# A change to a kernel

A Trainium2 kernel in Tile. Each change is traced through the code before it is run; then its result is given, and at the end why.

## The inputs

From the reference program:

~~~python
D_MODEL = 1024
BATCH = 1
SEQ = 256
DEPTH = 2
N_MIXERS = 2
CONV_WIDTH = 3
ATTN_GROUPS = ((128, 1), (512, 4), (2048, 16))
N_GROUPS = len(ATTN_GROUPS)
HEADS_PER_GROUP = 5
HEAD_DIM = 64
ATTN_WIDTH = N_GROUPS * HEADS_PER_GROUP * HEAD_DIM
ROPE_THETA = 10000.0
D_FF = 2816
N_EXPERTS = 8
TOP_K = 2
D_FF_EXPERT = 2816
RMS_EPS = 1e-6
N_EVEN = (DEPTH + 1) // 2
N_ODD = DEPTH // 2
kernel_name = "hybrid_conv_dilated_attn_moe_adaln"
_drawn_inputs = setup_inputs
def setup_inputs(seed: int = 0) -> dict:
    key = jax.random.key(seed)
    ks = jax.random.split(key, 20)
    D, F, FE, E = D_MODEL, D_FF, D_FF_EXPERT, N_EXPERTS
    def w(k, shape, fan_in, scale=1.0):
        return jax.random.normal(k, shape, jnp.float32) * (scale * fan_in ** -0.5)
    offsets = jax.random.randint(ks[2], (BATCH, 1), 0, 1024, dtype=jnp.int32)
    return {
        "x": jax.random.normal(ks[0], (BATCH, SEQ, D), jnp.float32),
        "c": jax.random.normal(ks[1], (BATCH, D), jnp.float32),
        "positions": offsets + jnp.arange(SEQ, dtype=jnp.int32)[None, :],
        "mod_w": w(ks[3], (DEPTH, 2, D, 3 * D), D, 0.5),
        "mod_b": 0.02 * jax.random.normal(ks[4], (DEPTH, 2, 3 * D), jnp.float32),
        "norm_g": 1.0 + 0.05 * jax.random.normal(ks[5], (DEPTH, 2, D), jnp.float32),
        "conv_w_in": w(ks[6], (N_EVEN, D, 3 * D), D),
        "conv_w": w(ks[7], (N_EVEN, CONV_WIDTH, D), CONV_WIDTH),
        "conv_w_out": w(ks[8], (N_EVEN, D, D), D),
        "ffn_w_gate": w(ks[9], (N_EVEN, D, F), D),
        "ffn_w_up": w(ks[10], (N_EVEN, D, F), D),
        "ffn_w_down": w(ks[11], (N_EVEN, F, D), F),
        "attn_w_qkv": w(ks[12], (N_ODD, D, 3 * ATTN_WIDTH), D),
        "attn_w_o": w(ks[13], (N_ODD, ATTN_WIDTH, D), ATTN_WIDTH),
        "router_w": w(ks[14], (N_ODD, D, E), D),
        "moe_w_gate": w(ks[15], (N_ODD, E, D, FE), D),
        "moe_w_up": w(ks[16], (N_ODD, E, D, FE), D),
        "moe_w_down": w(ks[17], (N_ODD, E, FE, D), FE),
        "final_g": 1.0 + 0.05 * jax.random.normal(ks[18], (D,), jnp.float32),
    }
def setup_inputs(seed=0):
    import zlib
    import numpy as np
    out = dict(_drawn_inputs(seed))
    spreads = {}
    factors = {}
    for name, (base, spread) in spreads.items():
        noise = np.random.default_rng([zlib.crc32(name.encode()), seed]).standard_normal(out[name].shape)
        drawn = base * np.exp(spread * noise) if base else spread * noise
        out[name] = __import__('jax').numpy.asarray(drawn.astype(out[name].dtype))
    for name, factor in factors.items():
        out[name] = (out[name] * factor).astype(out[name].dtype)
    return out
~~~

## The kernel

This version passes the check below. Parts that the changes do not touch are left out, as marked.

~~~python
from collections import deque
from contextlib import ExitStack
import numpy as np
import concourse.bass as bass
import concourse.tile as tile
from concourse import mybir
from concourse._compat import with_exitstack
F32 = mybir.dt.float32
F32R = mybir.dt.float32r
BF16 = mybir.dt.bfloat16
I32 = mybir.dt.int32
AF = mybir.ActivationFunctionType
OP = mybir.AluOpType
AX = mybir.AxisListType
P = 128
D = 1024
S = 256
NT = S // P
KT = D // P
FF = 2816
NE = 8
NH = 15
HPG = 5
HD = 64
AW = NH * HD
EPS = 1e-6
PIECES = [(c, min(512, FF - c)) for c in range(0, FF, 512)]
LAST = [(0, 512, [(k, min(4, 22 - k)) for k in range(0, 22, 4)]),
        (512, 256, [(0, 8), (8, 8), (16, 6)]),
        (768, 256, [(0, 8), (8, 8), (16, 4), (20, 2)])]
MAGIC = 12582912.0
BIG = 1.0e30
N_RAW = 5
N_SPLIT = 3
def turn_pieces():
    whole = int("28BE60DB9391054A7F09D5F47D4D377036D8A5664F10E4107F9458EAF7AEF158", 16)
    bits = [(whole >> (256 - 2 - 12 * (j + 1))) & 0xFFF for j in range(4)]
    return [float(np.float32(b * 2.0 ** (-2 - 12 * (j + 1)))) for j, b in enumerate(bits)]
@with_exitstack
def trunk_kernel(ctx: ExitStack, tc: tile.TileContext, a, out):
    nc = tc.nc
    ve, sc, pe, gp = nc.vector, nc.scalar, nc.tensor, nc.gpsimd
    cst = ctx.enter_context(tc.tile_pool(name="cst", bufs=1))
    pers = ctx.enter_context(tc.tile_pool(name="pers", bufs=1))
    ring = ctx.enter_context(tc.tile_pool(name="ring", bufs=2 * N_SPLIT))
    psum = ctx.enter_context(tc.tile_pool(name="psum", bufs=1, space=bass.MemoryType.PSUM))
    ctx.enter_context(tc.manual_schedule())
    def f32(ap):
        return ap.bitcast(F32)
    def mm_tile():
        return psum.tile([P, 1024], F32, name="mm", tag="mm", bufs=3)
    def tp_tile():
        return psum.tile([P, 512], F32, name="tp", tag="tp", bufs=2)
    def mm(o, l, r, start, stop):
        pe.matmul(o, l, r, start=start, stop=stop, skip_group_check=True)
    conv = ExitStack()
    early = conv.enter_context(tc.tile_pool(name="conv", bufs=1))
    cin = cst.tile([P, KT], F32, name="cin")
    nc.sync.dma_start(cin, a["c"].rearrange("b (p k) -> (b p) k", p=P))
    x = pers.tile([P, NT, D], F32, name="x")
    x_in = a["x"].rearrange("b (i p) d -> p (b i) d", p=P)
    cw_rows = cst.tile([24, P], F32, name="cw_rows")
    pos_i = cst.tile([P, NT], I32, name="pos_i")
    inv_f = cst.tile([P, 32], F32, name="inv_f")
    dif = cst.tile([P, P], F32, name="dif")
    gp.iota(dif, pattern=[[1, P]], base=0, channel_multiplier=-1, allow_small_or_imprecise_dtypes=True)
    ones = cst.tile([P, P], F32, name="ones")
    gp.memset(ones, 1.0)
    eps = cst.tile([P, 1], F32, name="eps")
    gp.memset(eps, 4 * EPS)
    ident = cst.tile([P, P], F32, name="ident")
    ve.tensor_scalar(ident, dif, 0.0, None, op0=OP.is_equal)
    csil = cst.tile([P, KT], F32, name="csil")
    sc.activation(csil, cin, AF.Silu)
    cb = early.tile([P, KT, 32], F32, name="cb")
    ve.tensor_copy(cb, csil[:, :, None].to_broadcast([P, KT, 32]))
    pick = [early.tile([P, P], F32, name=f"pick{n}") for n in range(2)]
    for n in range(2):
        gp.memset(pick[n], 0.0)
        for r in (64 * n, 64 * n + 32):
            gp.memset(pick[n][r:r + 1], 1.0)
    warm = cst.tile([P, 1], F32, name="warm")
    sc.activation(warm, eps, AF.Sqrt)
    class Unit:
        def __init__(self, half):
            self.half = half
            self.tiles = []
        def at(self, c0, cw, n=P):
            h, c0 = divmod(c0, self.half)
            assert c0 + cw <= self.half
            return tuple(t[:n, c0:c0 + cw] for t in self.tiles[h])
    class Stream:
        def __init__(self):
            self.items = deque()
            self.ready = deque()
            self.held = deque()
            self.slots = deque()
            for n in range(N_RAW):
                self.add_slot(f"raw{n}", lambda n=n: ring.tile([P, 2048], F32, name="raw", tag=f"raw{n}", bufs=1))
            self.late = deque()
            self.wait = False
        def add_slot(self, tag, make, once=False):
            self.slots.append((tag, make, once))
        def add_w(self, load, half, parts):
            self.items.append(("w", load, (half, parts)))
        def add_m(self, load, use):
            self.items.append(("m", load, use))
        def add_p(self, load, use):
            self.items.append(("p", load, use))
        def add_stop(self):
            self.items.append(("stop", None, None))
        def go(self):
            assert self.items[0][0] == "stop"
            self.items.popleft()
        def step(self, lo=True):
            kind, load, more = self.items.popleft()
            tag, make, once = self.slots.popleft()
            if not once:
                self.add_slot(tag, make)
            while any(callable(u) and u.tag == tag for u in self.ready):
                self.use_next()
            raw = make()
            load(raw)
            if kind == "m":
                self.late += more(raw)
                if lo:
                    self.finish()
                return
            if kind == "p":
                def use():
                    more(raw)
                use.tag = tag
                self.ready.append(use)
                return
            half, parts = more
            u = Unit(half)
            self.ready.append(u)
            for n, c0, c1 in parts:
                hi = ring.tile([P, 1024], F32R, name="whi", tag="whi")
                lo_ = ring.tile([P, 1024], F32R, name="wlo", tag="wlo")
                u.tiles.append((hi, lo_))
                sc.activation(hi[:n, :c1 - c0], raw[:n, c0:c1], AF.Copy)
                self.late.append(lambda lo_=lo_[:n, :c1 - c0], raw=raw[:n, c0:c1], hi=hi[:n, :c1 - c0]:
                                 ve.tensor_sub(lo_, raw, f32(hi)))
            if lo and not self.wait:
                self.finish()
        def finish(self, most=99):
            while self.late and most > 0:
                most -= 1
                self.late.popleft()()
        def use_next(self):
            for n, u in enumerate(self.ready):
                if callable(u):
                    del self.ready[n]
                    u()
                    return
        def room(self):
            if not self.items or self.items[0][0] == "stop":
                return False
            kind, _, more = self.items[0]
            n = len(more[1]) if kind == "w" else 0 if kind == "p" else 2
            return n + sum(len(u.tiles) for q in (self.ready, self.held) for u in q if not callable(u)) <= 2 * N_SPLIT
        def topup(self, most=99):
            n = len(self.ready)
            while self.room() and len(self.ready) - n < most:
                self.step()
        def get(self, most=99):
            while True:
                while not self.ready:
                    self.step()
                u = self.ready.popleft()
                if not callable(u):
                    break
                u()
            self.held.append(u)
            self.topup(most)
            return u
        def done(self, most=99):
            self.held.popleft()
            self.topup(most)
    st = Stream()
    def add_unit(w, k0, nk, c0, cw):
        def load(raw):
            nc.sync.dma_start(raw[:, :nk * cw].rearrange("p (k n) -> p k n", k=nk),
                              w[k0 * P:(k0 + nk) * P, c0:c0 + cw].rearrange("(k p) n -> p k n", p=P))
        n = nk * cw
        half = n // 2 if n > 1024 else n
        st.add_w(load, half, [(P, c, c + half) for c in range(0, n, half)])
    def add_row(acc, w, k):
        ve.scalar_tensor_tensor(acc, w, csil[:, k:k + 1], acc, op0=OP.mult, op1=OP.add)
    class Mod:
        def __init__(self, n):
            self.l, self.j = divmod(n, 2)
            self.w = a["mod_w"][self.l, self.j].rearrange("(p k) n -> p k n", p=P)
            self.b = a["mod_b"][self.l, self.j]
        def start_pe(self, pool, cols, dma=gp):
            self.acc = pool.tile([P, 512], F32, name="macc", bufs=2)
            self.summed = False
            gp.memset(self.acc, 0.0)
            for n, c0 in enumerate(cols):
                dma.dma_start(self.acc[64 * n:64 * n + 1], self.b[c0:c0 + 512].rearrange("(o n) -> o n", o=1))
        def add_pe(self, cols, q):
            def load(raw):
                for n, c0 in enumerate(cols):
                    nc.sync.dma_start(raw.rearrange("p (k s n) -> p k s n", k=2, s=2)[:, :, n, :],
                                      self.w[:, 2 * q:2 * q + 2, c0:c0 + 512])
            def use(raw):
                if q == 0:
                    self.sums = tp_tile()
                r = raw.rearrange("p (k s n) -> p k s n", k=2, s=2)
                for kk in range(2):
                    for n in range(2):
                        g = 32 * (2 * n + kk)
                        mm(self.sums[g:g + 32], cb[:, 2 * q + kk], r[:, kk, n], q == 0, q == 3)
                if q == 3:
                    ve.tensor_add(self.acc, self.acc, self.sums)
                    self.summed = True
            st.add_p(load, use)
        def start_ab(self):
            self.acc_ab = pers.tile([P, 2, 2, 512], F32, name="acc_ab")
            gp.memset(self.acc_ab, 0.0)
            for n in range(2):
                gp.dma_start(self.acc_ab[0:1, :, n], self.b[n * D:(n + 1) * D].rearrange("(o h n) -> o h n", o=1, h=2))
        def start_rows(self, dma=gp):
            self.A, self.B = (lambda t: (t[:, 0], t[:, 1]))(pers.tile([P, 2, D], F32, name="rows"))
            dma.dma_start(self.A[0:1], a["norm_g"][self.l, self.j].rearrange("(o n) -> o n", o=1))
            self.gb = pers.tile([P, D], F32, name="gb")
            gp.partition_broadcast(self.gb, self.A[0:1], channels=P)
        def start_g(self):
            self.acc_g = pers.tile([P, D], F32, name="acc_g")
            gp.memset(self.acc_g, 0.0)
            gp.dma_start(self.acc_g[0:1], self.b[2 * D:3 * D].rearrange("(o n) -> o n", o=1))
        def add_ab(self, h, q):
            def load(raw):
                for s in range(2):
                    c0 = s * D + h * 512
                    nc.sync.dma_start(raw.rearrange("p (k s n) -> p k s n", k=2, s=2)[:, :, s, :],
                                      self.w[:, 2 * q:2 * q + 2, c0:c0 + 512])
            def use(raw):
                r = raw.rearrange("p (k s n) -> p k s n", k=2, s=2)
                return [lambda kk=kk: add_row(self.acc_ab[:, h], r[:, kk], 2 * q + kk) for kk in range(2)]
            st.add_m(load, use)
        def add_g(self, q):
            def load(raw):
                nc.sync.dma_start(raw.rearrange("p (k n) -> p k n", k=2),
                                  self.w[:, 2 * q:2 * q + 2, 2 * D:3 * D])
            def use(raw):
                r = raw.rearrange("p (k n) -> p k n", k=2)
                return [lambda kk=kk: add_row(self.acc_g, r[:, kk], 2 * q + kk) for kk in range(2)]
            st.add_m(load, use)
        summed = False
        def rows_ab(self, h):
            c = slice(h * 512, h * 512 + 512)
            p1, p0 = tp_tile(), tp_tile()
            if self.summed:
                mm(p1, pick[1], self.acc, True, True)
                mm(p0, pick[0], self.acc, True, True)
            else:
                mm(p1, ones, self.acc_ab[:, h, 1], True, True)
                mm(p0, ones, self.acc_ab[:, h, 0], True, True)
            sc.activation(self.B[:, c], p0, AF.Copy)
            ve.scalar_tensor_tensor(self.A[:, c], p1, 1.0, self.gb[:, c], op0=OP.add, op1=OP.mult)
            self.summed = False
        def rows_g(self, hs=(0, 1)):
            if hs[0] == 0:
                self.G = pers.tile([P, D], F32, name="rowG")
            for h in hs:
                c = slice(h * 512, h * 512 + 512)
                p0 = tp_tile()
                mm(p0, ones, self.acc_g[:, c], True, True)
                sc.activation(self.G[:, c], p0, AF.Copy)
    mods = [Mod(s) for s in range(4)]
    def plan(units, extra):
        n, m, k = len(units), len(extra), 0
        for i, u in enumerate(units):
            u()
            while k < m and k * n < (i + 1) * m:
                extra[k]()
                k += 1
    def unit(*args):
        return lambda: add_unit(*args)
    def mod_ab(n, hs):
        return [lambda h=h, q=q: mods[n].add_ab(h, q) for h in hs for q in range(4)]
    def mod_g(n):
        return [lambda q=q: mods[n].add_g(q) for q in range(4)]
    w_in, w_out = a["conv_w_in"][0], a["conv_w_out"][0]
    COLS = (D, 2 * D, 0)
    def mod_pe(n, *cols):
        return [lambda q=q: mods[n].add_pe(cols, q) for q in range(4)]
    def in_order(*units):
        for u in units:
            u()
    def in_unit(n, kh, col):
        return unit(w_in, 4 * kh, 4, COLS[n] + 512 * col, 512)
# ... lines 295 to 298 left out
    ws = [in_unit(n, 1, 0) for n in range(3)] + [in_unit(n, kh, 1) for n in range(3) for kh in range(2)]
    more = mod_ab(1, (0,)) + mod_g(0)
    for w in ws:
        in_order(w, *more[:1])
        more = more[1:]
    for q in range(4):
        add_unit(w_out, 2 * q, 2, 0, D)
    def swiglu_units(wg, wu):
        us = []
        for c0, cw in PIECES:
            for w in (wg, wu):
                nk = 2048 // cw
                us += [unit(w, k0, nk, c0, cw) for k0 in range(0, KT, nk)]
        return us
    def ffn_order(us):
        return [us[0], us[2], us[1], us[3]] + us[4:]
    def down_units(wd):
        return [unit(wd, 2 * q, 2, 0, D) for q in range(FF // 256)]
# ... lines 317 to 325 left out
    QKV = [(AW, 512), (AW + 512, 448), (0, 512), (512, 448), (2 * AW, 512), (2 * AW + 512, 448)]
# ... lines 327 to 331 left out
    in_order(*os[:2], *late_g[:2], os[2])
    def load_last(raw):
        nc.sync.dma_start(raw[:, :D], w_o[6 * P:7 * P, :])
        nc.sync.dma_start(raw[:HD, D:], w_o[7 * P:AW, :])
    st.add_w(load_last, D, [(P, 0, D), (HD, D, 2 * D)])
    in_order(*late_g[2:])
    for e in range(NE):
        units = swiglu_units(a["moe_w_gate"][0, e], a["moe_w_up"][0, e])
        if e < NE - 1:
            units += down_units(a["moe_w_down"][0, e])
        else:
            units += [unit(a["moe_w_down"][0, e], k, nk, c0, cw) for c0, cw, ks in LAST for k, nk in ks]
        for u in units:
            u()
    ss = {}
    def square_sum(i, h):
        if h == 0:
            ss[i] = pers.tile([P, 2], F32, name="ss", bufs=4)
        scr = pers.tile([P, 512], F32, name="scr", tag="rtmp", bufs=2)
        sc.activation(scr, x[:, i, h * 512:h * 512 + 512], AF.Square, accum_out=ss[i][:, h:h + 1])
    def rstd_of(i):
        v = pers.tile([P, 1], F32, name="var", bufs=2)
        ve.tensor_scalar(v, ss[i][:, 0:1], ss[i][:, 1:2], 1.0 / D, op0=OP.add, op1=OP.mult)
        r = pers.tile([P, 1], F32, name="rms", bufs=2)
        sc.activation(r, v, AF.Sqrt, bias=eps, scale=4.0)
        ve.tensor_scalar(v, v, EPS, -4.0, op0=OP.add, op1=OP.mult)
        ve.reciprocal(r, r)
        t = pers.tile([P, 1], F32, name="nwt", bufs=2)
        ve.scalar_tensor_tensor(t, r, v, r, op0=OP.mult, op1=OP.mult)
        y = pers.tile([P, 1], F32, name="rstd", bufs=4)
        ve.scalar_tensor_tensor(y, t, 3.0, r, op0=OP.add, op1=OP.mult)
        return y
    def modulated(i, rstd, mod, hs, h=None):
        if h is None:
            h = pers.tile([P, D], F32, name="h", tag="h", bufs=2)
        c = slice(hs[0] * 512, hs[-1] * 512 + 512)
        ve.scalar_tensor_tensor(h[:, c], x[:, i, c], rstd, mod.A[:, c], op0=OP.mult, op1=OP.mult)
        ve.tensor_add(h[:, c], h[:, c], mod.B[:, c])
        return h
    def split_to(hi, lo, src):
        sc.activation(hi, src, AF.Copy)
        ve.tensor_sub(lo, src, f32(hi))
    def transposed(h, i, q, hT):
        p = tp_tile().rearrange("p (k t) -> p k t", k=4)
        for k in range(4):
            pe.transpose(p[:, k], h[:, (4 * q + k) * P:(4 * q + k + 1) * P], ident)
        split_to(hT[0][:, 4 * q:4 * q + 4, i * P:(i + 1) * P], hT[1][:, 4 * q:4 * q + 4, i * P:(i + 1) * P], p)
    def new_hT():
        return (pers.tile([P, KT, S], F32R, name="hTh"), pers.tile([P, KT, S], F32R, name="hTl"))
    def residual(i, h, po, mod, squares=True):
        c = slice(h * 512, h * 512 + 512)
        tmp = pers.tile([P, 512], F32, name="rtmp", tag="rtmp", bufs=2)
        ve.tensor_mul(tmp, po, mod.G[:, c])
        ve.tensor_add(x[:, i, c], x[:, i, c], tmp)
        if squares:
            square_sum(i, h)
    def wide(po, u, xT, k0, nk, cw, first, last):
        for kk in range(nk):
            k = k0 + kk
            for f in range(cw // P):
                o = po[:, f * S:(f + 1) * S]
                hi, lo = u.at(kk * cw + f * P, P)
                mm(o, hi, xT[0][:, k], first and kk == 0 and f % 2 == 0, False)
                mm(o, hi, xT[1][:, k], False, False)
                mm(o, lo, xT[0][:, k], False, last and kk == nk - 1)
    def rows(po, u, xs, first, last, cols=(0, 512)):
        n = len(xs)
        for kk, (xh, xl) in enumerate(xs):
            r = xh.shape[0]
            for c0 in cols:
                wh, wl = u.at(kk * D + c0, 512, r)
                o = po[c0 // 512]
                mm(o, xh, wh, first and kk == 0, False)
                mm(o, xh, wl, False, False)
                mm(o, xl, wh, False, last and kk == n - 1)
    def out_proj(n_units, act, after, ahead, mid, tail=N_SPLIT, start=None, each=lambda q: None, between=None):
        first, second, both = mm_tile(), mm_tile(), mm_tile()
        po = [[both[:, :512], first[:, :512]], [second[:, :512], both[:, 512:]]]
        for q in range(0, n_units - tail, 2):
            us = [st.get() for _ in range(min(2, n_units - tail - q))]
            for i in range(NT):
                if q == 0 and i == 1 and between is not None:
                    between()
                for n, u in enumerate(us):
                    rows(po[i], u, act(q + n, i), q + n == 0, False)
                    if i == NT - 1:
                        if start is not None and q + n == n_units - tail - 1:
                            start()
                        st.done()
# ... lines 421 to 423 left out
        for h in range(2):
            for u, q in zip(us, qs):
                rows(po[0], u, act(q, 0), q == 0, q == n_units - 1, (512 * h,))
            after(0, h, po[0][h])
        for h in range(2):
            for n, (u, q) in enumerate(zip(us, qs)):
                mid(h, n)
                rows(po[1], u, act(q, 1), q == 0, q == n_units - 1, (512 * h,))
                if h == 1:
                    st.done(ahead[n] if n < len(ahead) else 0)
            after(1, h, po[1][h])
    def transition(mod_prev, mod, hs=(0, 1), rs=None):
        nxt = {}
        def after(i, h, po):
            residual(i, h, po, mod_prev)
            if h == 0:
                return
            r = rstd_of(i)
            if rs is not None:
                rs[i] = r
            nxt[i] = modulated(i, r, mod, hs)
        return nxt, after
    cosw = cst.tile([P, NT, 64], F32, name="cosw")
    sinw = cst.tile([P, NT, 32], F32, name="sinw")
    order = (0, 2, 1)
    masks = [cst.tile([P, 3, (i + 1) * P], BF16, name=f"mk{i}") for i in range(NT)]
    def make_angles():
        def whole(o, i_):
            ve.tensor_scalar(o, i_, MAGIC, None, op0=OP.add)
            ve.tensor_scalar(o, o, -MAGIC, None, op0=OP.add)
        n = NT * 32
        room = pers.tile([P, 16, n], F32, name="angle", tag="rtmp", bufs=2)
        tmp, rnd, hi, lo = room[:, 0:7], room[:, 7:14], room[:, 14], room[:, 15]
        ang, t1, t2 = (rnd[:, k] for k in range(3))
        posf = cst.tile([P, NT], F32, name="posf")
# ... lines 459 to 463 left out
        ve.tensor_sub(hi, t1, t2)
        ve.tensor_sub(lo, ang, hi)
        yield
        pieces = turn_pieces()
        for k, (src, piece) in enumerate([(hi, c) for c in pieces] + [(lo, c) for c in pieces[:3]]):
            ve.tensor_scalar(tmp[:, k], src, piece, None, op0=OP.mult)
        whole(rnd, tmp)
        ve.tensor_sub(tmp, tmp, rnd)
        yield
        turn, quarter = hi, lo
        ve.tensor_reduce(turn, tmp.rearrange("p k n -> p n k"), axis=AX.X, op=OP.add)
        whole(t2, turn)
# ... lines 476 to 485 left out
    def make_masks():
        for i in range(NT):
            n = (i + 1) * P
            tmp = pers.tile([P, 2, n], I32, name="mdif", tag="rtmp", bufs=2)
            di, dm = tmp[:, 0], tmp[:, 1]
            gp.iota(di, pattern=[[-1, n]], base=i * P, channel_multiplier=1)
            tmp = pers.tile([P, 4, n], F32, name="mask", tag="h", bufs=2)
# ... lines 493 to 501 left out
    rw = cst.tile([P, KT, NE], F32, name="rw")
    col_a = cst.tile([P, KT], F32, name="col_a")
    shift = cst.tile([P, NE], F32, name="shift")
    tri = cst.tile([P, NE, NE], F32, name="tri")
    upper = cst.tile([P, P], BF16, name="upper")
    ones_b = cst.tile([P, P], BF16, name="ones_b")
    slot = None
    def make_routing():
        nonlocal slot
        nc.sync.dma_start(rw, a["router_w"][0].rearrange("(k p) e -> p k e", p=P))
        gp.iota(tri, pattern=[[1, NE], [-1, NE]], base=0, channel_multiplier=0, allow_small_or_imprecise_dtypes=True)
        ve.tensor_scalar(tri, tri, 0.0, None, op0=OP.is_gt)
        ve.tensor_scalar(upper, dif, 0.0, None, op0=OP.is_gt)
        ve.memset(ones_b, 1.0)
        slot = cst.tile([P, P], F32, name="slot", tag="dif")
        gp.iota(slot, pattern=[[1, P]], base=1, channel_multiplier=0, allow_small_or_imprecise_dtypes=True)
    pool = early
    m0 = mods[0]
    st.step()
    for i in range(NT):
        nc.sync.dma_start(x[:, i], x_in[:, i])
    m0.start_pe(pool, (0, D), nc.sync)
    m0.start_rows(nc.sync)
    st.step()
    for i in range(NT):
        for h in range(2):
            square_sum(i, h)
    rs = [rstd_of(i) for i in range(NT)]
    st.step()
    st.step()
    while st.ready:
        st.use_next()
    m0.rows_ab(0)
    m0.start_pe(pool, (512, D + 512))
    hT = new_hT()
    st.step(lo=False)
    h0 = [modulated(i, rs[i], m0, (0,)) for i in range(NT)]
    st.finish()
    st.step(lo=False)
    for i in range(NT):
        transposed(h0[i], i, 0, hT)
# ... lines 543 to 546 left out
    zT = (pool.tile([P, KT, S], F32R, name="zh"), pool.tile([P, KT, S], F32R, name="zl"))
    def conv_uc(cp, up):
        cs = pool.tile([P, 4, S], F32, name="cs", tag="cz")
        sc.activation(cs, cp.rearrange("p (f t) -> p f t", f=4), AF.Copy)
        v = pool.tile([P, 4, S + 2], F32, name="v")
        gp.memset(v[:, :, 0:2], 0.0)
        ve.tensor_mul(v[:, :, 2:], up.rearrange("p (f t) -> p f t", f=4), cs)
        return v
    def conv_sum(pc, v):
        t = pool.tile([P, 4, S], F32, name="tap")
        for f in range(4):
            sc.activation(t[:, f], v[:, f, 0:S], AF.Copy, scale=cwt[:, pc * 4 + f:pc * 4 + f + 1])
        for f in range(4):
            for w in (1, 2):
                j = w * 8 + pc * 4 + f
                ve.scalar_tensor_tensor(t[:, f], v[:, f, w:w + S], cwt[:, j:j + 1], t[:, f], op0=OP.mult, op1=OP.add)
        return t
    def conv_b(pc, bp, t):
        z = pool.tile([P, 4, S], F32, name="z", tag="cz")
        for f in (0, 2):
            fs = slice(f, f + 2)
            ve.tensor_mul(z[:, fs], bp.rearrange("p (f t) -> p f t", f=4)[:, fs], t[:, fs])
            sc.activation(zT[0][:, pc * 4 + f:pc * 4 + f + 2], z[:, fs], AF.Copy)
        for f in (0, 2):
            fs = slice(f, f + 2)
            ks = slice(pc * 4 + f, pc * 4 + f + 2)
            ve.tensor_sub(zT[1][:, ks], z[:, fs], f32(zT[0][:, ks]))
    ps = [mm_tile() for _ in range(3)]
    for n in range(3):
        u = st.get()
        if n == 2:
            m0.rows_ab(1)
            m0.start_g()
        wide(ps[n], u, hT, 0, 4, 512, True, False)
        if n == 2:
            for i in range(NT):
                modulated(i, rs[i], m0, (1,), h0[i])
        st.done()
    st.go()
    st.step(lo=False)
    for i in range(NT):
        transposed(h0[i], i, 1, hT)
# ... lines 589 to 591 left out
    cwt = cst.tile([P, 24], F32, name="cwt")
# ... lines 593 to 595 left out
    for n in range(3):
        u = st.get()
        wide(ps[n], u, hT, 4, 4, 512, False, True)
        if n == 1:
            v = conv_uc(ps[0], ps[1])
# ... lines 601 to 606 left out
    for n in range(3):
        for kh in range(2):
# ... lines 609 to 611 left out
            wide(ps[n], u, hT, 4 * kh, 4, 512, kh == 0, kh == 1)
            if kh == 1 and n == 1:
                v = conv_uc(ps[0], ps[1])
            if kh == 1 and n == 2:
                conv_b(1, ps[2], t)
            st.done()
            if kh == 1 and n == 1:
                t = conv_sum(1, v)
    rs = {}
    nxt, after = transition(m0, mods[1], (0,), rs)
    hT = new_hT()
    def start():
        mods[1].start_pe(pool, (512, D + 512))
        m0.rows_g()
        mods[1].start_g()
# ... lines 627 to 640 left out
    with tc.tile_pool(name="ffn", bufs=1) as pool:
        acts = (pool.tile([P, FF // P, S], F32R, name="ah"), pool.tile([P, FF // P, S], F32R, name="al"))
        hooks = {9: lambda: mods[1].rows_g((0,)), 10: lambda: (mods[1].rows_g((1,)), mods[2].start_g()),
                 0: make_routing}
        side = deque([make_masks(), make_angles()])
        idx = 0
        for n, (c0, cw) in enumerate(PIECES):
            nk = 2048 // cw
            pair = [mm_tile() for _ in range(2)]
            turns = [(w, k0) for w in range(2) for k0 in range(0, KT, nk)]
            for w, k0 in ffn_order(turns) if n == 0 else turns:
                u = st.get()
                if idx == 1:
# ... lines 654 to 657 left out
                if idx in hooks:
                    hooks[idx]()
                elif side and idx > 3 and next(side[0], side) is side:
                    side.popleft()
                idx += 1
            w = cw // P * S
            sg = pers.tile([P, 1024], F32, name="sgh", tag="h", bufs=2)
# ... lines 665 to 668 left out
        def after(i, h, po):
            if (i, h) == (1, 0):
                def later():
                    residual(1, 0, po, mods[1], False)
                put_off.append(later)
                return
            residual(i, h, po, mods[1])
            if (i, h) == (0, 1):
                r = rstd_of(0)
                nxt[0] = modulated(0, r, mods[2], (0,))
                modulated(0, r, mods[2], (1,), nxt[0])
        def mid(h, n):
            if (h, n) == (1, 1):
                st.step(lo=False)
                transposed(nxt[0], 0, 0, hT)
                put_off.pop()()
            if (h, n) == (1, 2):
                transposed(nxt[0], 0, 1, hT)
                square_sum(1, 0)
                st.step(lo=False)
                st.finish(2)
        def each(q):
            if q < 2:
                mods[2].rows_ab(q)
            if q == 1:
                mods[3].start_ab()
# ... lines 695 to 706 left out
    pool = attn.enter_context(tc.tile_pool(name="attn", bufs=1))
    if True:
        kT = pool.tile([P, 8, S], F32, name="kT")
        qT = pool.tile([P, 8, S], F32, name="qT")
        vv = pool.tile([P, NT, AW], F32, name="vv")
        oT = None
        pend = deque()
        def rope_post(po, i, cw, dst, b0):
            nh = cw // HD
            src = po[:, :cw].rearrange("p (h d) -> p h d", d=HD)
            r = pool.tile([P, 512], F32, name="rope", bufs=3)
            sign = -1.0 if dst is qT else 1.0
            r2 = pool.tile([P, 512], F32, name="rope2")
            rv = r[:, :cw].rearrange("p (h d) -> p h d", d=HD)
# ... lines 721 to 727 left out
            def later():
                p = tp_tile()
                nb = (cw + P - 1) // P
                for b in range(nb):
                    w = min(P, cw - b * P)
                    pe.transpose(p[:w, b * P:(b + 1) * P], r[:, b * P:b * P + w], ident)
                full = cw // P
                sc.activation(dst[:, b0:b0 + full, i * P:(i + 1) * P],
                              p[:, :full * P].rearrange("p (b t) -> p b t", t=P), AF.Copy, scale=sign)
                if full < nb:
                    sc.activation(dst[:HD, b0 + full, i * P:(i + 1) * P], p[:HD, full * P:(full + 1) * P], AF.Copy,
                                  scale=sign)
            pend.append(later)
        its = [(j, i) for j in range(HPG) for i in range(NT)]
        Ss, Ps, PTs = {}, {}, {}
        scale = HD ** -0.5
        def head(j, g):
            hd = order[g] * HPG + j
            return hd, slice(HD * (hd % 2), HD * (hd % 2) + HD)
        def scores(it):
# ... lines 748 to 750 left out
            for g in range(3):
                hd, rs_ = head(j, g)
                mm(pv[:, g, :n], qT[rs_, hd // 2, i * P:(i + 1) * P], kT[rs_, hd // 2, :n], True, True)
            s = pool.tile([P, 3, S], F32, name="s", bufs=3)
            mx = pool.tile([P, 1], F32, name="mx", bufs=3)
            den = pool.tile([P, 1], F32, name="den", bufs=3)
# ... lines 757 to 759 left out
        def expo(it):
            n = (it[1] + 1) * P
            s, mx, den = Ss[it]
            sc.activation(s[:, :, :n], s[:, :, :n], AF.Exp, bias=mx, scale=-1.0, accum_out=den)
        def norm(it):
            n = (it[1] + 1) * P
            s, mx, den = Ss[it]
            ve.reciprocal(den, den)
            ve.tensor_scalar(s[:, :, :n], s[:, :, :n], den, None, op0=OP.mult)
        def probs(it):
            s = Ss.pop(it)[0]
            n = it[1] + 1
            p = mm_tile()[:, :768].rearrange("p (g t) -> p g t", g=6)
            for g in range(3):
                for b in range(n):
                    pe.transpose(p[:, g * n + b], s[:, g, b * P:(b + 1) * P], ident)
            Ps[it] = p
        def probs_out(it):
            n = it[1] + 1
            pt = pers.tile([P, 6, P], F32, name="pt", tag="h", bufs=2)
            sc.activation(pt[:, :3 * n], Ps.pop(it)[:, :3 * n], AF.Copy)
            PTs[it] = pt
# ... lines 782 to 799 left out
        for n, (c0, cw) in enumerate(QKV):
# ... lines 801 to 809 left out
            def part(i, kh, u):
                for kk in range(4):
                    k = 4 * kh + kk
                    ts = slice(i * P, (i + 1) * P)
                    wh, wl = u.at(kk * cw, cw)
                    o = pos[i][:, :cw]
                    mm(o, hT[0][:, k, ts], wh, k == 0, False)
                    mm(o, hT[0][:, k, ts], wl, False, False)
                    mm(o, hT[1][:, k, ts], wh, False, k == KT - 1)
            def post(i):
                while len(pend) > (1 if n < 4 else 0):
                    pend.popleft()()
                if n < 4:
                    rope_post(pos[i], i, cw, kT if n < 2 else qT, 4 * (n % 2))
                else:
                    sc.activation(vv[:, i, (n - 4) * 512:(n - 4) * 512 + cw], pos[i][:, :cw], AF.Copy)
            if n == 0:
# ... lines 827 to 836 left out
                post(1)
            else:
                for kh in range(2):
                    u = st.get()
                    if n == len(QKV) - 1 and kh == 1:
                        scores(its[0])
                        expo(its[0])
                        norm(its[0])
                    for i in range(NT):
                        part(i, kh, u)
                        if kh == 1:
                            post(i)
                    st.done(0 if n == len(QKV) - 1 and kh == 1 else 99)
        def router_scale(q):
            p = tp_tile().rearrange("p (k t) -> p k t", k=4)
            for k in range(4):
                pe.transpose(p[:, k], mods[3].A[:, (4 * q + k) * P:(4 * q + k + 1) * P], ident)
            sc.activation(col_a[:, 4 * q:4 * q + 4], p[:, :, 0], AF.Copy)
            p = tp_tile().rearrange("p (k t) -> p k t", k=4)
            for k in range(4):
                pe.transpose(p[:, k], mods[3].B[:, (4 * q + k) * P:(4 * q + k + 1) * P], ident)
            bT.append(pool.tile([P, 4, P], F32, name="bT", tag="rope", bufs=3))
            sc.activation(bT[q], p, AF.Copy)
        def router_shift():
            lp = tp_tile()
            for k in range(KT):
                mm(lp[:, :NE], bT[k // 4][:, k % 4], rw[:, k], k == 0, k == KT - 1)
            ve.tensor_copy(shift, lp[:, :NE])
            ve.tensor_mul(rw, rw, col_a[:, :, None].to_broadcast([P, KT, NE]))
        bT = []
        N = len(its)
        oT = new_hT()
        def turn(n):
# ... lines 870 to 880 left out
            if n in (7, 9):
                st.step(lo=False)
            if 7 <= n < 11:
                st.finish(1)
# ... lines 885 to 888 left out
            if n == 10:
                st.add_slot("acc_ab", lambda: pers.tile([P, 2048], F32, name="raw", tag="acc_ab"))
# ... lines 891 to 896 left out
        def attn_act(q, i):
            r = []
            for k in (2 * q, 2 * q + 1):
                m = P if k < 7 else HD
                r.append((oT[0][:m, k, i * P:(i + 1) * P], oT[1][:m, k, i * P:(i + 1) * P]))
            return r
    moe = hT32 = lg = pairs = sel = gates = px = None
    def attention_end():
# ... lines 905 to 907 left out
        moe = ctx.enter_context(tc.tile_pool(name="moe", bufs=1))
        early_raw = moe.tile([P, 3, 2048], F32, name="early_raw", tag="acts")
        for n in range(3):
            st.add_slot(f"early{n}", lambda n=n: early_raw[:, n], once=True)
        hT32 = moe.tile([P, KT, S], F32, name="hT32", tag="xgl")
        lg = moe.tile([P, NT, NE], F32, name="lg")
        pairs = moe.tile([P, NT, 2, NE, NE], F32, name="pairs", tag="xgh")
        sel = moe.tile([P, NT, NE], BF16, name="sel")
        gates = moe.tile([P, NT, NE], F32, name="gates")
        px = moe.tile([P, NT, NE], F32, name="px")
    def router(i, q, lp):
        for k in range(4 * q, 4 * q + 4):
            mm(lp[:, :NE], hT32[:, k, i * P:(i + 1) * P], rw[:, k], k == 0, k == KT - 1)
    def for_router(i, q):
        p = tp_tile().rearrange("p (k t) -> p k t", k=4)
        for k in range(4):
            pe.transpose(p[:, k], x[:, i, (4 * q + k) * P:(4 * q + k + 1) * P], ident)
        sc.activation(hT32[:, 4 * q:4 * q + 4, i * P:(i + 1) * P], p, AF.Copy)
    def choose(i, lp):
# ... lines 927 to 935 left out
        rank = moe.tile([P, NE], F32, name="rank", bufs=2)
        ve.tensor_reduce(rank, gt, axis=AX.X, op=OP.add)
        ve.tensor_scalar(sel[:, i], rank, 1.5, None, op0=OP.is_lt)
    def place():
        pp = tp_tile()
        for i in range(NT):
            o = pp[:, i * NE:(i + 1) * NE]
            mm(o, upper, sel[:, i], i == 0, i == 0)
            for b in range(i):
                mm(o, ones_b, sel[:, b], False, b == i - 1)
        for i in range(NT):
            ve.scalar_tensor_tensor(px[:, i], pp[:, i * NE:(i + 1) * NE], 1.0, sel[:, i], op0=OP.add, op1=OP.mult)
    def weigh(i):
        mx = moe.tile([P, 1], F32, name="rmx", bufs=2)
        ve.tensor_reduce(mx, lg[:, i], axis=AX.X, op=OP.max, negate=True)
        ex = moe.tile([P, NE], F32, name="rex", bufs=2)
        sc.activation(ex, lg[:, i], AF.Exp, bias=mx)
        den = moe.tile([P, 1], F32, name="rden", bufs=2)
        ve.scalar_tensor_tensor(gates[:, i], ex, 1.0, sel[:, i], op0=OP.mult, op1=OP.mult, accum_out=den)
        ve.reciprocal(den, den)
        ve.tensor_scalar(gates[:, i], gates[:, i], den, None, op0=OP.mult)
    xg, Gs, GTs = {}, {}, {}
    def one_hot(pr):
        G = pers.tile([P, NT, 2, P], F32R, name="G", tag="gb")
        for i in range(NT):
            for b in range(2):
                e = 2 * pr + b
                ve.tensor_scalar(G[:, i, b], slot, px[:, i, e:e + 1], None, op0=OP.is_equal)
        Gs[pr] = G
    def gather(pr, part):
        if part == 0:
            xg[pr] = (moe.tile([P, KT, S], F32R, name="xgh"), moe.tile([P, KT, S], F32R, name="xgl", tag="xgl"))
        which, q = divmod(part, 2)
        src = (hh, hl)[which]
        G = Gs[pr]
        p = mm_tile()
        for k in range(4):
            o = p[:, k * S:(k + 1) * S]
            for i in range(NT):
                mm(o, src[:, i, (4 * q + k) * P:(4 * q + k + 1) * P], G[:, i].rearrange("p b n -> p (b n)"),
                   i == 0 and k % 2 == 0, i == NT - 1)
        dst = xg[pr][which][:, 4 * q:4 * q + 4].rearrange("p k t -> p (k t)")
        if part in (0, 1) or (pr, part) == (0, 2):
            sc.activation(dst, p, AF.Copy)
        else:
            ve.tensor_copy(dst, p)
    def gather_t(pr):
        G = Gs[pr]
        GT = moe.tile([P, 2, S], F32R, name="GT", bufs=2)
        p = tp_tile()
        for b in range(2):
            for i in range(NT):
                pe.transpose(p[:, b * S + i * P:b * S + (i + 1) * P], f32(G[:, i, b]), ident)
        sc.activation(GT.rearrange("p b t -> p (b t)"), p, AF.Copy)
        GTs[pr] = GT
    def finish_expert(e, po, hs=(0, 1), tiles=[]):
        if hs[0] == 0:
            tiles[:] = (pers.tile([P, D], F32R, name="oh", tag="acc_g"),
                        pers.tile([P, D], F32R, name="ol", tag="rtmp", bufs=2),
                        pers.tile([P, D], F32, name="og", tag="h", bufs=2))
# ... lines 996 to 1003 left out
        def back(i, h):
            l = GTs[e // 2][:, e % 2, i * P:(i + 1) * P]
            p = tp_tile()
            c = slice(h * 512, h * 512 + 512)
            mm(p, l, oh[:, c], True, False)
            mm(p, l, ol[:, c], False, True)
            ve.scalar_tensor_tensor(x[:, i, c], p, gates[:, i, e:e + 1], x[:, i, c], op0=OP.mult, op1=OP.add)
        return [lambda i=i, h=h: back(i, h) for h in hs for i in range(NT)]
    def overflow():
        wg, wu, wd = a["moe_w_gate"][0], a["moe_w_up"][0], a["moe_w_down"][0]
        ov = pers.tile([P, 1536], F32, name="ov", tag="rows")
        gov = moe.tile([P, NT, NE], F32, name="gov")
# ... lines 1016 to 1018 left out
        for i in range(NT):
            hs = pers.tile([P, D], F32, name="ovs", tag="acc_g")
# ... lines 1021 to 1027 left out
            for e in range(NE):
                for f0 in range(0, FF, 256):
                    for n, w in enumerate((wg, wu)):
                        for k in range(0, KT, 2):
                            wt = pers.tile([P, 2, 256], F32, name="ovw", tag="rtmp", bufs=2)
# ... lines 1033 to 1043 left out
                    for f in range(2):
                        r0 = f0 + f * P
                        for h in range(2):
                            wt = pers.tile([P, 512], F32, name="ovd", tag="rtmp", bufs=2)
                            nc.sync.dma_start(wt, wd[e, r0:r0 + P, h * 512:h * 512 + 512])
                            mm(po[:, h * 512:h * 512 + 512], sT[:, f], wt, r0 == 0, r0 + P == FF)
                for h in range(2):
                    c = slice(h * 512, h * 512 + 512)
                    og = pers.tile([P, 512], F32, name="ovo", tag="rtmp", bufs=2)
# ... lines 1053 to 1056 left out
    def after(i, h, po):
        nonlocal hh, hl
        if (i, h) == (1, 0):
            for_router(0, 1)
        elif (i, h) == (1, 1):
            hh = pers.tile([P, NT, D], F32R, name="hh", tag="hTh")
            hl = pers.tile([P, NT, D], F32R, name="hl", tag="hTl")
            sc.activation(hh[:, 0], nxt[0], AF.Copy)
        residual(i, h, po, mods[2])
        if (i, h) == (0, 1):
            rs[0] = rstd_of(0)
    def mid(h, n):
# ... lines 1069 to 1074 left out
        elif (h, n) == (1, 2):
            nxt[0] = pers.tile([P, D], F32, name="h", tag="h", bufs=2)
# ... lines 1077 to 1080 left out
    A, B = mods[3].A, mods[3].B
    def each(q):
        for _ in range(2):
            st.step()
    out_proj(4, attn_act, after, (), mid, each=each, between=attention_end)
    lp = tp_tile()
    router(1, 0, lp)
    for_router(1, 1)
    router(1, 1, lp)
    ve.tensor_sub(hl[:, 0], nxt[0], f32(hh[:, 0]))
    rs[1] = rstd_of(1)
    nxt[1] = pers.tile([P, D], F32, name="h", tag="h", bufs=2)
    ve.scalar_tensor_tensor(nxt[1], x[:, 1], rs[1], A, op0=OP.mult, op1=OP.mult)
    choose(1, lp)
    ve.tensor_add(nxt[1], nxt[1], B)
    st.add_slot("rows", lambda: pers.tile([P, 2048], F32, name="raw", tag="rows"))
    st.step(lo=False)
    sc.activation(hh[:, 1], nxt[1], AF.Copy)
    place()
    one_hot(0)
    ve.tensor_sub(hl[:, 1], nxt[1], f32(hh[:, 1]))
    st.finish()
    gather(0, 0)
    gather(0, 2)
    most = moe.tile([P, 1], F32, name="most")
    over = moe.tile([P, 1], I32, name="over")
    def rest():
        gather(0, 1)
        gather(0, 3)
    def for_output():
        mods[3].rows_g()
        gather_t(0)
        for i in range(NT):
            weigh(i)
        cnt = tp_tile()
        for i in range(NT):
            mm(cnt[:, :NE], ones_b, sel[:, i], i == 0, i == NT - 1)
        ve.tensor_reduce(most, cnt[:, :NE], axis=AX.X, op=OP.max)
        ve.tensor_scalar(over, most, P + 0.5, None, op0=OP.is_gt)
    def start_fg():
        nonlocal fg
        fg = pers.tile([P, D], F32, name="fg", tag="gb")
        gp.dma_start(fg[0:1], a["final_g"].rearrange("(o n) -> o n", o=1))
        gp.partition_broadcast(fg, fg[0:1], channels=P)
    acts = fg = None
    due = deque([(1, rest), (24, for_output)])
    used = 0
    def soon(n, fn):
        due.append((used + n, fn))
    def used_one():
        nonlocal used
        st.done(99 if used else 0)
        used += 1
        for _ in range(len(due)):
            when, fn = due.popleft()
            if when <= used:
                fn()
            else:
                due.append((when, fn))
    for e in range(NE):
        if e == NE - 2:
            start_fg()
        pr, b = divmod(e, 2)
        xh, xl = xg[pr]
        bs = slice(b * P, (b + 1) * P)
        for n, (c0, cw) in enumerate(PIECES):
            po = mm_tile()
            nk = 2048 // cw
            for w in range(2):
                for k0 in range(0, KT, nk):
                    quiet = e == NE - 1 and n == 3 and w == 0 and k0 == 0
                    u = st.get(0 if quiet else 99 if used else 1)
                    for kk in range(nk):
                        k = k0 + kk
                        wh, wl = u.at(kk * cw, cw)
                        o = po[:, w * 512:w * 512 + cw]
                        mm(o, xh[:, k, bs], wh, k == 0, False)
                        mm(o, xh[:, k, bs], wl, False, False)
                        mm(o, xl[:, k, bs], wh, False, k == KT - 1)
                    if quiet:
                        flag = nc.values_load(over[0:1, 0:1], min_val=0, max_val=1)
                        with tc.If(flag > 0):
                            overflow()
                    used_one()
            act = pers.tile([P, 512], F32, name="act", tag="h", bufs=2)
            sc.activation(act[:, :cw], po[:, :cw], AF.Silu)
            ve.tensor_mul(act[:, :cw], act[:, :cw], po[:, 512:512 + cw])
            def later(act=act, c0=c0, cw=cw):
                nonlocal acts
                p = tp_tile()
                nf = cw // P
                for f in range(nf):
                    pe.transpose(p[:, f * P:(f + 1) * P], act[:, f * P:(f + 1) * P], ident)
                if acts is None:
                    acts = moe.tile([P, 2, FF], F32R, name="acts")
                split_to(acts[:, 0, c0:c0 + cw], acts[:, 1, c0:c0 + cw], p[:, :cw])
            soon(4 if e == 0 and n == 0 else 2, later)
        if b == 1 and e < NE - 1:
            one_hot(pr + 1)
        def act_e(k):
            return acts[:, 0, k * P:(k + 1) * P], acts[:, 1, k * P:(k + 1) * P]
        if e == NE - 1:
            break
        po = mm_tile()
        for q in range(FF // 256):
            u = st.get()
            rows((po[:, :512], po[:, 512:]), u, [act_e(2 * q), act_e(2 * q + 1)], q == 0, q == FF // 256 - 1)
            used_one()
            if b == 1:
                if 2 <= q < 6:
                    gather(pr + 1, q - 2)
                elif q == 6:
                    gather_t(pr + 1)
        for n, fn in enumerate(finish_expert(e, po)):
            soon(3 + n, fn)
    sums = moe.tile([P, NT, len(LAST)], F32, name="sums")
    y = moe.tile([P, NT, D], F32, name="y", tag="xgl")
    og = pers.tile([P, D], F32, name="og", tag="h", bufs=2)
    cols = [slice(c0, c0 + cw) for c0, cw, _ in LAST]
    pos = []
    def gated(n):
        ve.tensor_mul(og[:, cols[n]], pos[n], mods[3].G[:, cols[n]])
    def last_back(n, i):
        c = cols[n]
        p = tp_tile()[:, :c.stop - c.start]
        mm(p, f32(GTs[NE // 2 - 1][:, 1, i * P:(i + 1) * P]), og[:, c], True, True)
        ve.scalar_tensor_tensor(x[:, i, c], p, gates[:, i, NE - 1:NE], x[:, i, c], op0=OP.mult, op1=OP.add)
    def last_sum(n, i):
        c = cols[n]
        scr = pers.tile([P, 512], F32, name="scr", tag="rtmp", bufs=2)
        sc.activation(scr[:, :c.stop - c.start], x[:, i, c], AF.Square, accum_out=sums[:, i, n:n + 1])
    def times_fg(n, i):
        ve.tensor_mul(y[:, i, cols[n]], x[:, i, cols[n]], fg[:, cols[n]])
    between = {(0, 4): ([(setattr, st, "wait", True)], [(setattr, st, "wait", False)]),
               (0, 5): ([(gated, 0), (st.finish,)], []),
               (1, 0): ([(last_back, 0, 0), (sc.activation, warm, eps, AF.Sqrt)], [(last_sum, 0, 0)]),
               (1, 1): ([(last_back, 0, 1)], [(last_sum, 0, 1)]),
               (1, 2): ([(gated, 1)], [(times_fg, 0, 0)]),
               (2, 0): ([], [(last_back, 1, 0), (last_sum, 1, 0), (times_fg, 0, 1)]),
               (2, 1): ([], [(last_back, 1, 1), (last_sum, 1, 1), (times_fg, 1, 0)]),
               (2, 2): ([], [(times_fg, 1, 1)])}
    for n, (c0, cw, ks) in enumerate(LAST):
        pos.append(mm_tile()[:, :cw])
        for m, (k0, nk) in enumerate(ks):
            u = st.get()
# ... lines 1226 to 1242 left out
    v = moe.tile([P, NT], F32, name="v")
    r = moe.tile([P, NT], F32, name="r")
    t = moe.tile([P, NT], F32, name="t")
# ... lines 1246 to 1260 left out
_INS = ["x", "c", "positions", "mod_w", "mod_b", "norm_g", "conv_w_in", "conv_w", "conv_w_out", "ffn_w_gate",
        "ffn_w_up", "ffn_w_down", "attn_w_qkv", "attn_w_o", "router_w", "moe_w_gate", "moe_w_up", "moe_w_down",
        "final_g"]
def build(arrays):
    import concourse.bacc as bacc
    nc = bacc.Bacc("TRN2", target_bir_lowering=False, num_devices=1)
    args = {}
    for name, arr in arrays.items():
        args[name] = nc.dram_tensor(f"in_{name}_dram", arr.shape, mybir.dt.from_np(arr.dtype),
                                    kind="ExternalInput").ap()
    out = nc.dram_tensor("out_0_dram", (1, S, D), F32, kind="ExternalOutput").ap()
    with tile.TileContext(nc) as tc:
        trunk_kernel(tc, args, out)
    return nc
def kernel(**inputs):
    from concourse.bass_utils import run_bass_kernel_spmd
    arrays = {name: np.ascontiguousarray(inputs[name]) for name in _INS}
    freq = 10000.0 ** (-np.arange(0, HD, 2) / HD)
    arrays["inv_freq"] = np.ascontiguousarray(np.broadcast_to(freq.astype(np.float32), (P, HD // 2)))
    nc = build(arrays)
    r = run_bass_kernel_spmd(nc, [{f"in_{n}_dram": v for n, v in arrays.items()}], core_ids=[0])
    return r.results[0]["out_0_dram"]
~~~

## The check

Each version is built for the chip and then run in the instruction-level simulator with its race detector on. The run must end, and the outputs must be finite and agree with the reference within bounds. A version can fail by a data race, a semaphore race, a deadlock, NaN or inf, wrong values, a read of memory that it has not written, or a refusal by the build. The simulator fills memory that was never written with NaN and refuses most reads of bytes that still belong to an earlier tile. Tile gives a tile its slot at its first write; tiles of one tag take their slots in the order in which the code first writes them, while other ready work may be reordered; a deadlock over slots is found when the kernel is built.

## Change 1, to the kernel above

~~~diff
--- before.py
+++ after.py
@@ -98,6 +98,7 @@
             for n in range(N_RAW):
                 self.add_slot(f"raw{n}", lambda n=n: ring.tile([P, 2048], F32, name="raw", tag=f"raw{n}", bufs=1))
             self.late = deque()
+            self.loaded = deque()
             self.wait = False
         def add_slot(self, tag, make, once=False):
             self.slots.append((tag, make, once))
@@ -112,7 +113,7 @@
         def go(self):
             assert self.items[0][0] == "stop"
             self.items.popleft()
-        def step(self, lo=True):
+        def load(self):
             kind, load, more = self.items.popleft()
             tag, make, once = self.slots.popleft()
             if not once:
@@ -121,6 +122,11 @@
                 self.use_next()
             raw = make()
             load(raw)
+            self.loaded.append((kind, more, tag, raw))
+        def step(self, lo=True):
+            if not self.loaded:
+                self.load()
+            kind, more, tag, raw = self.loaded.popleft()
             if kind == "m":
                 self.late += more(raw)
                 if lo:
@@ -155,9 +161,9 @@
                     u()
                     return
         def room(self):
-            if not self.items or self.items[0][0] == "stop":
+            if not self.loaded and (not self.items or self.items[0][0] == "stop"):
                 return False
-            kind, _, more = self.items[0]
+            kind, more = self.loaded[0][:2] if self.loaded else self.items[0][::2]
             n = len(more[1]) if kind == "w" else 0 if kind == "p" else 2
             return n + sum(len(u.tiles) for q in (self.ready, self.held) for u in q if not callable(u)) <= 2 * N_SPLIT
         def topup(self, most=99):
@@ -1150,6 +1156,8 @@
                 for k0 in range(0, KT, nk):
                     quiet = e == NE - 1 and n == 3 and w == 0 and k0 == 0
                     u = st.get(0 if quiet else 99 if used else 1)
+                    for _ in range(4 * quiet):
+                        st.load()
                     for kk in range(nk):
                         k = k0 + kk
                         wh, wl = u.at(kk * cw, cw)
~~~

### Trace

1. Hunks in order.
 - `__init__`: a new deque `loaded`, Python only.
 - `step` is split: `load` pops an item and a slot, calls `make()`, issues the DMA and appends `(kind, more, tag, raw)`. It touches the raw slots.
 - `step` calls `load` only if `loaded` is empty, then takes the oldest entry.
 - `room` looks at `loaded[0]` before `items[0]`.
 - In the expert loop, `for _ in range(4 * quiet): st.load()` runs once, after `st.get(0)` and before the `tc.If` holding `overflow()`.

2. Do the tuples fit? `self.items[0][::2]` gives (kind, more), as does `loaded[0][:2]`. Each `raw` is written by its own DMA before `step` reads it, and entries leave in load order. Outside the quiet trip `loaded` holds at most one entry, immediately removed, so earlier behaviour is unchanged. This closes.

3. Which items are loaded early? A 512-wide piece has 2 × 2 units, the 256-wide piece 2: 5·4 + 2 = 22, plus 11 down units, makes 33 per expert. Seven experts make 231. For e = 7, n = 3 there are 12 more, so 243 units precede the quiet one. Each has two ring tiles, and `room` allows six, so `done(99)` leaves three ready. `get(0)` takes one without refill: 246 units have been stepped. The loads are MoE units 247 to 250, gate/up weights with two tiles each; no stop and no empty queue.

4. Can a loaded slot be overwritten before it is consumed? Printed recurring slots are raw0–raw4, `acc_ab` and `rows`, seven in all. Four loads take four different ones, and no further load happens until `loaded` empties. That closes among stream items, but slots shared with other code remain.

5. Does anything between these DMAs and their ACT copies use the same tags? Between them stands `overflow()`, with `ov = pers.tile([P, 1536], F32, name="ov", tag="rows")`. The stream has `st.add_slot("rows", lambda: pers.tile([P, 2048], F32, name="raw", tag="rows"))`. Pool `pers` has bufs=1, so both need the one slot. Is `rows` among the four?

6. Slot order. At `attention_end` the deque holds six recurring slots followed by early0–early2, which are `once`. Let s be the steps from there to the adding of `rows`, of which m are MoE units and p older items. For s ≤ 6, steps 1–6 use the six slots, 7–9 the early ones, 10 to 9+s the re-added ones, and `rows` comes at step 10+s. Its MoE index is 10+s−p = 10+m, then every seventh: residue 3+m modulo 7.

7. What can m be? Parts of `mid` and `out_proj` are left out, so m is not printed. The `whi` ring has six buffers, three units' worth, and another `st.step(lo=False)` follows the adding before any MoE matmul reads those units. Hence m + 1 ≤ 3 and m is 0, 1 or 2, giving residue 3, 4 or 5. Units 247–250 have residues 2, 3, 4 and 5 (245 = 35·7). Each possible m hits a loaded unit: 248, 249 or 250.

8. Is s ≤ 6 needed? With s of 7 to 9 the remaining early slots and all six others precede `rows`, whose first use is step 16, MoE index 16−p. With m ≤ 2, p is at least 5 then; p = 5 gives 11, residue 4, also a hit. The printed order (`load_last`, two remaining `late_g` if the list has four) suggests p near 3, so the first formula applies. A further slot added in an omitted line would alter this; none is printed.

9. Follow the hit. The DMA writes the `rows` raw tile before the If. Its readers, `sc.activation(hi..., raw...)` and the later `ve.tensor_sub(lo_, raw, f32(hi))`, are emitted by a `step` reached only through `used_one()`, after the If. `ov` gets its slot at its first write inside `overflow()`, which needs the raw tile released, hence those readers done. They follow the block in program order, under `tc.manual_schedule()`, and cannot enter it. The block waits on what comes behind it: a cycle. A zero flag at run time does not help, since the body is built regardless. Previously each raw load of the expert loop had its readers issued with it, and `get(0)` kept the gap empty.

10. Other hazards: the DMAs are ordinary sync-queue loads into SBUF with unchanged shapes, and no PSUM bank or tile size is added. Nothing is met earlier.

11. Weighing: the one fault is the `rows` slot held by a prefetched unit across `overflow()`. It does not depend on timing, only on the slot count, which lands for every m allowed. The forecast is a slot deadlock found at build.

Verdict before the run: it deadlocks (chance of passing: 8 in 100).

### Result

The version deadlocked.

~~~text
DeadlockException: Deadlock detected!
Tile ov_10992 (needed by I-10991, BassTileConditionalBlock from kernel.py::1170) is waiting for a slot of tag 'rows' of pool 'pers' (bufs=1); all of that tag's slots are held by raw_10959.
If the tiles on a line above must be live at the same time, raise bufs= for their tag or give some of them another tag.
  line 1288, in kernel: nc = build(arrays)
  line 1280, in build: with tile.TileContext(nc) as tc:
~~~

## Trying a fix

Step 9 found it: `raw_10959` is the prefetched `rows` tile, `ov_10992` the overflow tile, and I-10991 the conditional block behind which its readers stand. The repair lets the early loads take ring slots only, passing over `rows` and the other `pers` slot, `acc_ab`.

~~~diff
--- before.py
+++ after.py
@@ -1158,4 +1158,6 @@
                     u = st.get(0 if quiet else 99 if used else 1)
                     for _ in range(4 * quiet):
+                        while not st.slots[0][0].startswith("raw"):
+                            st.slots.rotate(-1)
                         st.load()
                     for kk in range(nk):
~~~

Five `raw` slots serve four loads, so the rotation ends and no slot is taken twice. Their earlier contents belong to stepped units, whose readers stand before the block, and `overflow()` prints no tag of the ring. The slot order changes afterwards, but each slot remains once in the deque. The remaining risk is a loaded tile whose readers follow the conditional block, or an omitted line; no space is added, so a pass is likely. Chance of passing: 83 in 100.

The patched version passed the check.

The run confirms that the four early loads no longer hold a slot which `overflow()` needs; the patched version was not run on a chip. The patch cures the fault and keeps all four loads. It gives up free slot choice: the loads skip `rows` and `acc_ab`, so one can take a slot whose readers were issued more recently.

## Why change 1 failed

The rule comes from the message and the code: with one slot per tag and under `tc.manual_schedule()`, a tile that a conditional block allocates must find the tile that held that slot when the block starts released by readers placed before the block. Before the change, each `step` of the expert loop issued a raw tile's readers with its load, and `st.get(0)` kept further loads out of the gap.

On a chip. The build stops while the instructions are being ordered, so no program exists and nothing reaches a chip.

The trace in hindsight. Steps 5 and 9 decided it. Steps 6 to 8 rested on partly omitted lines (`attention_end`, `mid`, `out_proj`) for the slot order, and left a further hidden slot as an open doubt; the result settles that `rows` was among the four slots loaded. One sentence of step 2 is false: after the quiet trip `loaded` still holds three of the four entries, since `room` lets `used_one()` take only one there. Its conclusion that earlier behaviour is unchanged stands, and the verdict does not rest on that sentence. The count of step 3 holds: 231 + 12 + 3 = 246 units stepped, so 247 to 250 are loaded early, with residues 2 to 5 modulo 7.

To carry over. When loads are moved ahead of a conditional block while their readers stay behind it, check every slot those loads can take against the tags that the block's body allocates, even if the body is not expected to run.
